# A change to a kernel

A Trainium2 kernel in raw Bass. Each change is traced through the code before it is run; then its result is given, and at the end why.

## The inputs

From the reference program:

~~~python
D_MODEL = 1024
BATCH = 1
SEQ = 512
DEPTH = 2
RG_WIDTH = 1024
RG_BLOCKS = 16
RG_BLOCK_DIM = RG_WIDTH // RG_BLOCKS
CONV_WIDTH = 4
RG_C = 8.0
SB_HEADS = 8
SB_HEAD_DIM = 64
SB_WIDTH = SB_HEADS * SB_HEAD_DIM
FOX_HEADS = 8
FOX_HEAD_DIM = 64
FOX_WIDTH = FOX_HEADS * FOX_HEAD_DIM
N_BRANCHES = 3
D_FF = 2816
Q_BLOCK = 128
N_SUBLAYERS = 3
EPS = 1e-6
IN_SIZES = (RG_WIDTH, RG_WIDTH, 3 * SB_WIDTH, 3 * FOX_WIDTH, FOX_HEADS, N_BRANCHES * D_MODEL)
N_IN = sum(IN_SIZES)
kernel_name = "hybrid_rglru_stickbreak_fox_macaron_adaln"
_drawn_inputs = setup_inputs
def setup_inputs(seed: int = 0) -> dict:
    key = jax.random.key(seed)
    ks = jax.random.split(key, 32)
    f32 = jnp.float32
    L, D = DEPTH, D_MODEL
    def nrm(k, shape, fan_in, mult=1.0):
        return jax.random.normal(k, shape, f32) * (mult * fan_in ** -0.5)
    def gain(k, shape):
        return 1.0 + 0.01 * jax.random.normal(k, shape, f32)
    def small(k, shape):
        return 0.01 * jax.random.normal(k, shape, f32)
    a_c = jax.random.uniform(ks[12], (L, RG_WIDTH), f32, 0.9, 0.999)
    a = a_c ** (1.0 / RG_C)
    rg_lam = jnp.log(a) - jnp.log1p(-a)
    return {
        "x": jax.random.normal(ks[0], (BATCH, SEQ, D), f32),
        "c": jax.random.normal(ks[1], (BATCH, D), f32),
        "ffn1_norm": gain(ks[2], (L, D)),
        "ffn1_w1": nrm(ks[3], (L, D, D_FF), D),
        "ffn1_w3": nrm(ks[4], (L, D, D_FF), D),
        "ffn1_w2": nrm(ks[5], (L, D_FF, D), D_FF),
        "mix_norm": gain(ks[6], (L, D)),
        "w_in": nrm(ks[7], (L, D, N_IN), D),
        "conv_w": nrm(ks[8], (L, CONV_WIDTH, RG_WIDTH), CONV_WIDTH),
        "conv_b": small(ks[9], (L, RG_WIDTH)),
        "rg_wa": nrm(ks[10], (L, RG_BLOCKS, RG_BLOCK_DIM, RG_BLOCK_DIM), RG_BLOCK_DIM),
        "rg_ba": small(ks[11], (L, RG_WIDTH)),
        "rg_wx": nrm(ks[13], (L, RG_BLOCKS, RG_BLOCK_DIM, RG_BLOCK_DIM), RG_BLOCK_DIM),
        "rg_bx": small(ks[14], (L, RG_WIDTH)),
        "rg_lam": rg_lam,
        "fox_bf": jax.random.uniform(ks[15], (L, FOX_HEADS), f32, 2.0, 5.0),
        "merge_b": small(ks[16], (L, N_BRANCHES * D)),
        "w_rg": nrm(ks[17], (L, RG_WIDTH, D), RG_WIDTH),
        "w_sb": nrm(ks[18], (L, SB_WIDTH, D), SB_WIDTH),
        "w_fox": nrm(ks[19], (L, FOX_WIDTH, D), FOX_WIDTH),
        "w_o": nrm(ks[20], (L, D, D), D),
        "ffn2_norm": gain(ks[21], (L, D)),
        "ffn2_w1": nrm(ks[22], (L, D, D_FF), D),
        "ffn2_w3": nrm(ks[23], (L, D, D_FF), D),
        "ffn2_w2": nrm(ks[24], (L, D_FF, D), D_FF),
        "ada_w": nrm(ks[25], (L, D, N_SUBLAYERS * 3 * D), D, 0.1),
        "ada_b": small(ks[26], (L, N_SUBLAYERS * 3 * D)),
        "final_norm": gain(ks[27], (D,)),
        "final_ada_w": nrm(ks[28], (D, 2 * D), D, 0.1),
        "final_ada_b": small(ks[29], (2 * D,)),
    }
def setup_inputs(seed=0):
    import zlib
    import numpy as np
    out = dict(_drawn_inputs(seed))
    spreads = {}
    factors = {'ffn1_norm': 8.0,
     'mix_norm': 7.141,
     'rg_ba': 40.046,
     'rg_bx': 32.16,
     'merge_b': 25.251,
     'ffn2_norm': 27.759,
     'final_norm': 39.027,
     'final_ada_b': 4.052,
     'conv_b': 5.665}
    for name, (base, spread) in spreads.items():
        noise = np.random.default_rng([zlib.crc32(name.encode()), seed]).standard_normal(out[name].shape)
        drawn = base * np.exp(spread * noise) if base else spread * noise
        out[name] = __import__('jax').numpy.asarray(drawn.astype(out[name].dtype))
    for name, factor in factors.items():
        out[name] = (out[name] * factor).astype(out[name].dtype)
    return out
~~~

## The kernel

This version passes the check below. Parts that the changes do not touch are left out, as marked.

~~~python
from contextlib import ExitStack
import concourse.bass as bass
from concourse import mybir
F32 = mybir.dt.float32
F32R = mybir.dt.float32r
ALU = mybir.AluOpType
ACT = mybir.ActivationFunctionType
AX = mybir.AxisListType
P = 128
D = 1024
T = 512
DEPTH = 2
DFF = 2816
KD = D // P
KF = DFF // P
UB = 8
HEADS = 8
PAIRS = HEADS
HD = 64
TT = T // P
EPS = 1e-6
HALF = (slice(0, T // 2), slice(T // 2, T))
NEG = -(2.0 ** 100)
FFN_UNITS = 2 * KF + KF * KD // UB
U_FFN = (0, FFN_UNITS + 88)
U_RG = FFN_UNITS
U_QKV = U_RG + 2 * KD
U_MERGE = U_QKV + 3 * PAIRS
U_WO = U_MERGE + 5 * KD
UNITS = 2 * FFN_UNITS + 88
AHEAD = 3
RAW, RING = 2, 4
assert UNITS % RING == 0 and U_WO + KD == U_FFN[1]
V_NORM1, V_NORM2, V_NORM3 = 0, 8, 16
V_ADAB = 24
V_CONVW = 96
V_CONVB, V_BA, V_BX, V_LAM = 128, 136, 144, 152
V_MERGEB = 160
V_FOXB = 184
NV = 185
SB_AT = [(0, 0), (1, 0), (2, 0), (1, 384)]
FX_AT = [(1, 384), (2, 0), (1, 0), (0, 0)]
CHUNK = [(0, 512), (512, 512), (1024, 256)]
NS = 1280
INSIDE = [n for n in range(KD) if (n + 1) * KF % UB]
TILE_ENDS = len(INSIDE)
QUAD = 32
G0 = 2
class Signal:
    def __init__(self, sem, per_layer, before=0):
        self.sem, self.per_layer, self.before = sem, per_layer, before
    def at(self, l, k):
        assert k + self.before > 0
        return l * self.per_layer + k + self.before
def trunk(nc, w_units, ada_w, vecs, wf, wab, c_rows, x_in, out):
    with ExitStack() as ctx:
        def sb(name, shape, dt=F32):
            return ctx.enter_context(nc.sbuf_tensor(name, shape, dt))
        def sig(name, per_layer=0, before=0):
            return Signal(ctx.enter_context(nc.semaphore(name)), per_layer, before)
        x = sb("x", [P, KD, T])
        h_hi = sb("h_hi", [P, KD, T], F32R)
        h_lo = sb("h_lo", [P, KD, T], F32R)
        raw = [sb(f"raw{i}", [P, UB, P]) for i in range(RAW)]
# ... lines 65 to 78 left out
        one_col = sb("one_col", [P, 1])
# ... lines 80 to 91 left out
        ARENA = 110720
        sb("arena", [P, ARENA // 4])
        def at(name, offset, shape, dt=F32):
            size = 4
            for s in shape[1:]:
                size *= s
            assert offset + size <= ARENA, (name, offset + size)
            return nc.alloc_sbuf_tensor_at(name, shape, dt, offset=base + offset)
# ... lines 100 to 128 left out
        e_f = [at(f"e_f{i}", 81920 + 10240 * i, [P, NS]) for i in range(2)]
        e_lo = [at(f"e_lo{i}", 81920 + 10240 * i, [P, NS], F32R) for i in range(2)]
        e_hi = [at(f"e_hi{i}", 87040 + 10240 * i, [P, NS], F32R) for i in range(2)]
# ... lines 132 to 140 left out
        bank = [ctx.enter_context(nc.psum_tensor(f"bank{i}", [P, T], F32)) for i in range(8)]
        BS = 6
# ... lines 143 to 212 left out
        kl = sig("kl", PAIRS)
        vt_ready = sig("vt_ready", PAIRS)
        vt_done = sig("vt_done", PAIRS)
        vh = sig("vh", PAIRS)
        vl = sig("vl", PAIRS)
        v_zero = sig("v_zero", 2)
        z_done = sig("z_done", 3 * 2 * PAIRS)
        abs_ready = sig("abs_ready", 3 * HEADS)
        exp_ready = sig("exp_ready", HEADS)
        lnp_ready = sig("lnp_ready", HEADS)
        sp_ready = sig("sp_ready", 3 * HEADS)
        sph = sig("sph", HEADS)
        spl = sig("spl", HEADS)
        suf_done = sig("suf_done", 3 * 2 * PAIRS)
        w_ready = sig("w_ready", 3 * HEADS)
        eh = sig("eh", HEADS)
        el = sig("el", HEADS)
        max_ready = sig("max_ready", TT * HEADS)
        p_ready = sig("p_ready", TT * HEADS)
        rs_ready = sig("rs_ready", HEADS)
        pn_ready = sig("pn_ready", TT * HEADS)
        ph = sig("ph", 3 * HEADS)
# ... lines 235 to 245 left out
            def load_unit(l, u, idx=None):
                sp.wait_ge(unit_lo.sem, unit_lo.at(l, u - RAW + 1))
                idx = l * UNITS + u if idx is None else idx
                sp.dma_start(raw[u % RAW][:, :, :], w_units[idx]).then_inc(raw_loaded[u % RAW].sem, 16)
            def load_ada(l, a):
                sp.wait_ge(ada_done.sem, ada_done.at(l, a - 1))
                sp.dma_start(ada[a % 2][:, :], ada_w[l * 72 + a + 16]).then_inc(ada_loaded[a % 2].sem, 16)
# ... lines 253 to 290 left out
        def _(gp):
            def const(i, fn):
                if i:
                    gp.wait_ge(consts.sem, i)
                fn().then_inc(consts.sem, 1)
# ... lines 296 to 306 left out
            def lo(l, u):
                gp.wait_ge(unit_hi.sem, unit_hi.at(l, u + 1))
                s = u % RING
                nc.gpsimd.tensor_tensor(w_lo[s][:, :, :], raw[u % RAW][:, :, :], w_hi[s][:, :, :].bitcast(F32),
                                        ALU.subtract).then_inc(unit_lo.sem, 1)
            def wab_lo_part(l, c):
                gp.wait_ge(wabh.sem, wabh.at(l, c + 1))
                nc.gpsimd.tensor_tensor(wab_lo[c % 2][:, :, :], wab_raw[:, c, :, :],
                                        wab_hi[c % 2][:, :, :].bitcast(F32), ALU.subtract).then_inc(wabl.sem, 1)
            with gp.Fori(0, DEPTH) as l:
                for u in range(UNITS):
# ... lines 318 to 323 left out
        def _(act):
            A = nc.scalar.activation
            def tick(l, u):
                n = u + AHEAD
                slot = n % RAW
                act.wait_ge(raw_loaded[slot].sem, raw_loaded[slot].at(l, 16 * (n // RAW + 1)))
                if n >= RING:
                    act.wait_ge(unit_done.sem, unit_done.at(l, n - RING + 1))
                A(w_hi[n % RING][:, :, :], raw[slot][:, :, :], ACT.Copy).then_inc(unit_hi.sem, 1)
            def square(l, m, n, cols=slice(0, T)):
                if n >= 3:
                    act.wait_ge(sqsum_ready.sem, sqsum_ready.at(l, 8 * m + n - 2))
                A((tmp[n % 2] if n else sqsum)[:, cols], x[:, n, cols], ACT.Square).then_inc(sq_ready.sem, 1)
            def norm(l, m, h):
                act.wait_ge(sumsq.sem, sumsq.at(l, 2 * m + h + 1))
                A(rstd[:, HALF[h]], bank[BS][:, HALF[h]], ACT.Ln, bias=eps_col[:, 0:1], scale=1.0 / D)\
                    .then_inc(ln_ready.sem, 1)
                act.wait_ge(ln_ready.sem, ln_ready.at(l, 2 * m + h + 1))
                A(rstd[:, HALF[h]], rstd[:, HALF[h]], ACT.Exp, scale=-0.5).then_inc(rstd_ready.sem, 1)
# ... lines 343 to 389 left out
            def g_round(l, s, f):
                act.wait_ge(g_ready.sem, g_ready.at(l, s * KF + f + 1))
                A(g_hi[:, f, :], tmp[2 + f % 2][:, :], ACT.Copy).then_inc(gh_ready.sem, 1)
            def rg_1(l, c):
                u = U_RG + 2 * c
                if c % 2:
                    tick(l, u)
                act.wait_ge(unit_done.sem, unit_done.at(l, u + 1))
                if c >= 2:
                    act.wait_ge(ix_ready.sem, ix_ready.at(l, c - 1))
                A(xa[c % 2][:, :], bank[2 * (c % 2)][:, :], ACT.Identity, bias=vec[:, V_CONVB + c:V_CONVB + c + 1],
                  scale=vec[:, V_CONVW + 24 + c:V_CONVW + 25 + c]).then_inc(xa0_ready.sem, 1)
                if c == 0:
                    act.wait_ge(wab_loaded.sem, wab_loaded.at(l, 16))
                if c >= 2:
                    act.wait_ge(gates_done.sem, gates_done.at(l, c - 1))
                A(wab_hi[c % 2][:, :, :], wab_raw[:, c, :, :], ACT.Copy).then_inc(wabh.sem, 1)
                tick(l, u + 1)
                act.wait_ge(unit_done.sem, unit_done.at(l, u + 2))
                if c >= 4:
                    act.wait_ge(yal.sem, yal.at(l, c - 3))
                A(gel[c % 4][:, :], bank[2 * (c % 2) + 1][:, :], ACT.Gelu_apprx_tanh).then_inc(gelu_ready.sem, 1)
            def rg_2(l, c0, nxt):
                both = (c0, c0 + 1)
                tick(l, U_RG + 2 * c0 + 4)
                nc.scalar.preload_act_table_set("sigmoid_and_others")
                for c in both:
                    s, b = c % 2, 4 + 2 * (c % 2)
                    act.wait_ge(gates_done.sem, gates_done.at(l, c + 1))
                    if c >= 2:
                        act.wait_ge(scan_ready.sem, scan_ready.at(l, c - 1))
                    A(gr[s][:, :], bank[b][:, :], ACT.Sigmoid, bias=vec[:, V_BA + c:V_BA + c + 1])\
                        .then_inc(r_ready.sem, 1)
                    A(gi[s][:, :], bank[b + 1][:, :], ACT.Sigmoid, bias=vec[:, V_BX + c:V_BX + c + 1])\
                        .then_inc(i_ready.sem, 1)
                for c in both:
                    if c == 0:
                        act.wait_ge(sp_set.sem, sp_set.at(l, 2))
                    act.wait_ge(r_ready.sem, r_ready.at(l, c + 1))
                    if c >= 2:
                        act.wait_ge(ya_ready.sem, ya_ready.at(l, c - 1))
                    A(gt[c % 2][:, :], gr[c % 2][:, :], ACT.Tanh, scale=pos_sp[:, c:c + 1]).then_inc(t_ready.sem, 1)
                nc.scalar.preload_act_table_set("natural_log_exp_and_others")
                for c in both:
                    act.wait_ge(t_ready.sem, t_ready.at(l, c + 1))
                    A(gr[c % 2][:, :], gr[c % 2][:, :], ACT.Exp, scale=neg_sp[:, c:c + 1]).then_inc(a_ready.sem, 1)
                if c0 == 0:
                    act.wait_ge(fx_step.sem, fx_step.at(l, 1))
                    A(fx_b[:, :], fx_a[:, :], ACT.Abs).then_inc(fx_act.sem, 1)
                    act.wait_ge(fx_act.sem, fx_act.at(l, 1))
                    A(fx_b[:, :], fx_b[:, :], ACT.Exp, scale=-1.0).then_inc(fx_act.sem, 1)
                    act.wait_ge(fx_act.sem, fx_act.at(l, 2))
                    A(fx_b[:, :], fx_b[:, :], ACT.Ln, bias=one_col[0:HEADS, 0:1]).then_inc(fx_act.sem, 1)
                nc.scalar.preload_act_table_set("sqrt_and_others")
                for c in both:
                    act.wait_ge(s_ready.sem, s_ready.at(l, c + 1))
                    A(gt[c % 2][:, :], gt[c % 2][:, :], ACT.Sqrt).then_inc(sqrt_ready.sem, 1)
                nc.scalar.preload_act_table_set(nxt)
            def q_round(l, p):
                u = U_QKV + 3 * p
                if p:
                    tick(l, u)
                act.wait_ge(unit_done.sem, unit_done.at(l, u + 1))
                if p:
                    act.wait_ge(z_done.sem, z_done.at(l, 6 * p))
                A(q_hi[:, :], bank[QKV_BANK(p, 0)][:, :], ACT.Copy, scale=HD ** -0.5).then_inc(qh.sem, 1)
            def k_round(l, p):
                u = U_QKV + 3 * p + 1
                tick(l, u)
                act.wait_ge(unit_done.sem, unit_done.at(l, u + 1))
                A(k_hi[:, :], bank[QKV_BANK(p, 1)][:, :], ACT.Copy).then_inc(kh.sem, 1)
            def v_copy(l, p):
                u = U_QKV + 3 * p + 2
                tick(l, u)
                act.wait_ge(unit_done.sem, unit_done.at(l, u + 1))
                if p:
                    act.wait_ge(vt_done.sem, vt_done.at(l, p))
                A(vt[:, :], bank[QKV_BANK(p, 2)][:, :], ACT.Copy).then_inc(vt_ready.sem, 1)
            def v_round(l, p):
                act.wait_ge(vt_done.sem, vt_done.at(l, p + 1))
                if p:
                    act.wait_ge(pv_head.sem, pv_head.at(l, 2 * p))
                if p == 0:
                    act.wait_ge(v_zero.sem, v_zero.at(l, 1))
                src = bank[7][:, :].rearrange("p (j e d) -> p j e d", j=TT, e=2)
                for e in range(2):
                    i = A(v_hi[:, :, e * (P + HD):e * (P + HD) + HD], src[:, :, e, :], ACT.Copy)
                i.then_inc(vh.sem, 1)
            def sb_1(l, p, e):
                n = 2 * p + e
                if n >= 2:
                    act.wait_ge(pv_head.sem, pv_head.at(l, n - 1))
                for c, (o, w) in enumerate(CHUNK):
                    act.wait_ge(z_done.sem, z_done.at(l, 3 * n + c + 1))
                    A(e_f[e][:, o:o + w], bank[ZB[e][c]][:, 0:w], ACT.Abs).then_inc(abs_ready.sem, 1)
                act.wait_ge(abs_ready.sem, abs_ready.at(l, 3 * n + 3))
                A(e_f[e][:, :], e_f[e][:, :], ACT.Exp, scale=-1.0).then_inc(exp_ready.sem, 1)
                act.wait_ge(exp_ready.sem, exp_ready.at(l, n + 1))
                A(e_f[e][:, :], e_f[e][:, :], ACT.Ln, bias=one_col[:, 0:1]).then_inc(lnp_ready.sem, 1)
            def sb_2(l, p, e):
                n = 2 * p + e
                for c, (o, w) in enumerate(CHUNK):
                    act.wait_ge(suf_done.sem, suf_done.at(l, 3 * n + 3))
                    A(e_f[e][:, o:o + w], bank[ZB[e][c]][:, 0:w], ACT.Exp).then_inc(w_ready.sem, 1)
            def fx_1(l, p, e):
                n = 2 * (p - 4) + e
                act.wait_ge(max_ready.sem, max_ready.at(l, TT * n + TT))
                for i in range(TT):
                    b, o = FX_AT[i]
                    A(e_f[e][:, 512 * b + o:512 * b + o + P * (i + 1)], bank[ZB[e][b]][:, o:o + P * (i + 1)], ACT.Exp,
                      bias=negmax[:, e, i:i + 1], accum_out=psums[:, e, i:i + 1]).then_inc(p_ready.sem, 1)
            def fx_2(l, p, e):
                n = 2 * (p - 4) + e
                act.wait_ge(suf_done.sem, suf_done.at(l, 6 * p + 3 * e + 3))
                for c, (o, w) in enumerate(CHUNK):
                    A(e_hi[e][:, o:o + w], bank[ZB[e][c]][:, 0:w], ACT.Copy).then_inc(ph.sem, 1)
            def y_round(l, p):
                act.wait_ge(pv_head.sem, pv_head.at(l, 2 * p + 2))
                if p == 0:
                    act.wait_ge(yal.sem, yal.at(l, KD))
                A(yb_hi[:, p, :], bank[7][:, :], ACT.Copy).then_inc(ybh.sem, 1)
            def merge(l, n):
                u = U_MERGE + 5 * n
                for g in range(3):
# ... lines 514 to 517 left out
                    A(sg[g][:, :], bank[g][:, :], ACT.Sigmoid,
                      bias=vec[:, V_MERGEB + 8 * g + n:V_MERGEB + 8 * g + n + 1]).then_inc(sg_ready.sem, 1)
                tick(l, u + 3)
                tick(l, u + 4)
# ... lines 522 to 603 left out
            for h in range(2):
                if h:
                    norm(DEPTH, -1, 1)
                for k in range(KD):
                    act.wait_ge(xr_ready.sem, xr_ready.at(DEPTH, 8 * h + k + 1))
                    t = fin[k // 2][:, k % 2, HALF[h]]
                    A(t, t, ACT.Identity, bias=mod[:, k:k + 1], scale=nscale[:, 0, k:k + 1]).then_inc(fin_ready.sem, 1)
        @block.vector
        def _(dve):
            V = nc.vector
            def ada_tile(l, a):
                col = (a + 16) % 72
                dve.wait_ge(ada_loaded[a % 2].sem, ada_loaded[a % 2].at(l, 16 * (a // 2 + 1)))
                V.tensor_tensor_reduce(ada[a % 2][:, :], ada[a % 2][:, :], c_act[:, :], 1.0, 0.0, ALU.mult, ALU.add,
                                       mod[:, col:col + 1]).then_inc(ada_done.sem, 1)
            def mod_bias(l, a1, c0, c1):
                dve.wait_ge(ada_done.sem, ada_done.at(l, a1))
                V.tensor_tensor(mod[:, c0:c1], mod[:, c0:c1], vec[:, V_ADAB + c0:V_ADAB + c1],
                                ALU.add).then_inc(mod_set.sem, 1)
            def scale_col(l, k, vnorm, group):
                dve.wait_ge(mod_set.sem, mod_set.at(l, k))
                V.scalar_tensor_tensor(out=nscale[:, group, :], in0=mod[:, 24 * group + 8:24 * group + 16], scalar=1.0,
                                       in1=vec[:, vnorm:vnorm + 8], op0=ALU.add,
                                       op1=ALU.mult).then_inc(nscale_set.sem, 1)
            def gate_col(l, s, group, half):
                V.tensor_scalar(gatec[:, :], mod[:, 24 * group + 16:24 * group + 24], 1.0, half, ALU.add,
                                ALU.mult).then_inc(gate_set.sem, 1)
                dve.wait_ge(gate_set.sem, gate_set.at(l, s + 1))
            def square_add(l, m, n, cols=slice(0, T), h=0):
                if n == 0:
                    return
                dve.wait_ge(sq_ready.sem, sq_ready.at(l, 9 * m + n + h + 1))
                if n > 1:
                    dve.wait_ge(sqsum_ready.sem, sqsum_ready.at(l, 8 * m + n + h - 1))
                V.tensor_tensor(sqsum[:, cols], sqsum[:, cols], tmp[n % 2][:, cols],
                                ALU.add).then_inc(sqsum_ready.sem, 1)
            def h_tiles(l, m, h):
                dve.wait_ge(rstd_ready.sem, rstd_ready.at(l, 2 * m + h + 1))
                j0 = 16 * (m + 1) + 8 * h
                def rest(k):
                    dve.wait_ge(hf_ready.sem, hf_ready.at(l, j0 + k + 1))
                    V.tensor_tensor(h_lo[:, k, HALF[h]], tmp[2 + k % 2][:, HALF[h]],
                                    h_hi[:, k, HALF[h]].bitcast(F32), ALU.subtract).then_inc(hl_ready.sem, 1)
                for k in range(KD):
                    if k >= 2:
# ... lines 649 to 653 left out
                rest(KD - 1)
            def x_add(bnk, n, cols=slice(0, T)):
                V.scalar_tensor_tensor(out=x[:, n, cols], in0=bnk[:, cols], scalar=gatec[:, n:n + 1], in1=x[:, n, cols],
                                       op0=ALU.mult, op1=ALU.add).then_inc(x_ready.sem, 1)
            def ffn(l, s):
                u0 = U_FFN[s]
                tiles = (lambda u: [u] if u < 56 else []) if s == 0 else (
                    lambda u: [56 + u - 6] if 6 <= u < 22 else [])
                def gl(f):
                    dve.wait_ge(gh_ready.sem, gh_ready.at(l, s * KF + f + 1))
                    V.tensor_tensor(g_lo[:, f, :], tmp[2 + f % 2][:, :], g_hi[:, f, :].bitcast(F32),
                                    ALU.subtract).then_inc(gl_ready.sem, 1)
                for f in range(KF):
                    for u in (2 * f, 2 * f + 1):
# ... lines 668 to 709 left out
            def rg_1(l, c):
                s = c % 2
                dve.wait_ge(xa0_ready.sem, xa0_ready.at(l, c + 1))
                for j in range(3):
                    if j:
                        dve.wait_ge(conv.sem, conv.at(l, 3 * c + j))
                    V.scalar_tensor_tensor(out=xa[s][:, 3 - j:T], in0=bank[2 * s][:, 0:T - 3 + j],
                                           scalar=vec[:, V_CONVW + 8 * j + c:V_CONVW + 8 * j + c + 1],
                                           in1=xa[s][:, 3 - j:T], op0=ALU.mult, op1=ALU.add).then_inc(conv.sem, 1)
                dve.wait_ge(conv.sem, conv.at(l, 3 * c + 3))
                if c >= 2:
                    dve.wait_ge(gates_done.sem, gates_done.at(l, c - 1))
                V.tensor_copy(xa_hi[s][:, :], xa[s][:, :]).then_inc(xah.sem, 1)
                dve.wait_ge(xah.sem, xah.at(l, c + 1))
                V.tensor_tensor(xa_lo[s][:, :], xa[s][:, :], xa_hi[s][:, :].bitcast(F32),
                                ALU.subtract).then_inc(xal.sem, 1)
            def rg_2(l, c0):
                both = (c0, c0 + 1)
                for c in both:
                    dve.wait_ge(i_ready.sem, i_ready.at(l, c + 1))
                    V.tensor_tensor(gi[c % 2][:, :], gi[c % 2][:, :], xa[c % 2][:, :], ALU.mult)\
                        .then_inc(ix_ready.sem, 1)
                for c in both:
                    s = c % 2
                    dve.wait_ge(a_ready.sem, a_ready.at(l, c + 1))
                    V.tensor_tensor(asq[s][:, :], gr[s][:, :], gr[s][:, :], ALU.mult).then_inc(asq_ready.sem, 1)
                    dve.wait_ge(asq_ready.sem, asq_ready.at(l, c + 1))
                    V.scalar_tensor_tensor(out=gt[s][:, :], in0=asq[s][:, :], scalar=1.0, in1=gt[s][:, :], op0=ALU.add,
                                           op1=ALU.mult).then_inc(s_ready.sem, 1)
                for c in both:
                    s, g = c % 2, c % 4
                    dve.wait_ge(ix_ready.sem, ix_ready.at(l, c + 1))
                    dve.wait_ge(sqrt_ready.sem, sqrt_ready.at(l, c + 1))
                    V.tensor_tensor(gi[s][:, :], gt[s][:, :], gi[s][:, :], ALU.mult).then_inc(u_ready.sem, 1)
                    dve.wait_ge(u_ready.sem, u_ready.at(l, c + 1))
                    V.tensor_tensor_scan(gt[s][:, :], gr[s][:, :], gi[s][:, :], 0.0, ALU.mult, ALU.add)\
                        .then_inc(scan_ready.sem, 1)
                    dve.wait_ge(scan_ready.sem, scan_ready.at(l, c + 1))
                    dve.wait_ge(gelu_ready.sem, gelu_ready.at(l, c + 1))
                    V.tensor_tensor(gel[g][:, :], gel[g][:, :], gt[s][:, :], ALU.mult).then_inc(ya_ready.sem, 1)
                    dve.wait_ge(ya_ready.sem, ya_ready.at(l, c + 1))
                    V.tensor_copy(ya_hi[:, c, :], gel[g][:, :]).then_inc(yah.sem, 1)
                    dve.wait_ge(yah.sem, yah.at(l, c + 1))
                    V.tensor_tensor(ya_lo[:, c, :], gel[g][:, :], ya_hi[:, c, :].bitcast(F32),
                                    ALU.subtract).then_inc(yal.sem, 1)
            def softplus_lambda(l):
                n = [0]
                def step(i):
                    i.then_inc(sp_step.sem, 1)
                    n[0] += 1
                    dve.wait_ge(sp_step.sem, sp_step.at(l, n[0]))
# ... lines 761 to 776 left out
                V.scalar_tensor_tensor(out=spc[:, 0, :], in0=spc[:, 4, :], scalar=2.0, in1=spc[:, 5, :],
                                       op0=ALU.mult, op1=ALU.add).then_inc(sp_exp.sem, 1)
                dve.wait_ge(sp_exp.sem, sp_exp.at(l, 2))
                V.tensor_scalar(neg_sp[:, :], spc[:, 0, :], -8.0, None, ALU.mult).then_inc(sp_set.sem, 1)
                V.tensor_scalar(pos_sp[:, :], spc[:, 0, :], 8.0, None, ALU.mult).then_inc(sp_set.sem, 1)
            def forget_1(l):
                dve.wait_ge(foxf_done.sem, foxf_done.at(l, 1))
                b = vec[0:HEADS, V_FOXB:V_FOXB + 1]
                V.tensor_scalar(fx_a[:, :], bank[7][0:HEADS, :], b, None, ALU.add).then_inc(fx_step.sem, 1)
            def forget_2(l):
                dve.wait_ge(fx_act.sem, fx_act.at(l, 1))
                V.memset(decay[:, :].bitcast(F32), 0.0).then_inc(nch.sem, 1)
                V.tensor_scalar(fx_a[:, :], fx_a[:, :], -1.0, 0.0, ALU.mult, ALU.max).then_inc(fx_step.sem, 1)
                dve.wait_ge(fx_step.sem, fx_step.at(l, 2))
                dve.wait_ge(fx_act.sem, fx_act.at(l, 3))
                V.tensor_tensor_scan(fx_c[:, :], fx_a[:, :], fx_b[:, :], 0.0, ALU.add, ALU.add)\
                    .then_inc(fx_step.sem, 1)
                dve.wait_ge(fx_step.sem, fx_step.at(l, 3))
                dve.wait_ge(nch.sem, nch.at(l, 1))
                V.tensor_copy(decay[0:HEADS, :], fx_c[:, :]).then_inc(nch.sem, 1)
                dve.wait_ge(nch.sem, nch.at(l, 2))
                V.tensor_tensor(decay[QUAD:QUAD + HEADS, :], fx_c[:, :], decay[0:HEADS, :].bitcast(F32),
                                ALU.subtract).then_inc(ncl.sem, 1)
            def q_rest(l, p):
                dve.wait_ge(qh.sem, qh.at(l, p + 1))
                V.scalar_tensor_tensor(out=q_lo[:, :], in0=bank[QKV_BANK(p, 0)][:, :], scalar=HD ** -0.5,
                                       in1=q_hi[:, :].bitcast(F32), op0=ALU.mult,
                                       op1=ALU.subtract).then_inc(ql.sem, 1)
            def k_rest(l, p):
                dve.wait_ge(kh.sem, kh.at(l, p + 1))
                V.tensor_tensor(k_lo[:, :], bank[QKV_BANK(p, 1)][:, :], k_hi[:, :].bitcast(F32),
                                ALU.subtract).then_inc(kl.sem, 1)
            def v_rest(l, p):
                if p == 0:
                    dve.wait_ge(v_zero.sem, v_zero.at(l, 2))
                dve.wait_ge(vh.sem, vh.at(l, p + 1))
                src = bank[7][:, :].rearrange("p (j e d) -> p j e d", j=TT, e=2)
                for e in range(2):
                    o = e * (P + HD)
                    i = V.tensor_tensor(v_lo[:, :, o:o + HD], src[:, :, e, :], v_hi[:, :, o:o + HD].bitcast(F32),
                                        ALU.subtract)
                i.then_inc(vl.sem, 1)
            def sb_softplus(l, p, e):
                n = 2 * p + e
                dve.wait_ge(lnp_ready.sem, lnp_ready.at(l, n + 1))
                for c, (o, w) in enumerate(CHUNK):
                    V.scalar_tensor_tensor(out=e_f[e][:, o:o + w], in0=bank[ZB[e][c]][:, 0:w], scalar=0.0,
                                           in1=e_f[e][:, o:o + w], op0=ALU.max,
                                           op1=ALU.add).then_inc(sp_ready.sem, 1)
                dve.wait_ge(sp_ready.sem, sp_ready.at(l, 3 * n + 3))
                V.tensor_copy(e_hi[e][:, :], e_f[e][:, :]).then_inc(sph.sem, 1)
                dve.wait_ge(sph.sem, sph.at(l, n + 1))
                V.tensor_tensor(e_lo[e][:, :], e_f[e][:, :], e_hi[e][:, :].bitcast(F32),
                                ALU.subtract).then_inc(spl.sem, 1)
            def sb_split(l, p, e):
                n = 2 * p + e
                dve.wait_ge(w_ready.sem, w_ready.at(l, 3 * n + 3))
                V.tensor_copy(e_hi[e][:, :], e_f[e][:, :]).then_inc(eh.sem, 1)
                dve.wait_ge(eh.sem, eh.at(l, n + 1))
                V.tensor_tensor(e_lo[e][:, :], e_f[e][:, :], e_hi[e][:, :].bitcast(F32),
                                ALU.subtract).then_inc(el.sem, 1)
            def fx_max(l, p, e):
                n = 2 * (p - 4) + e
                dve.wait_ge(pv_head.sem, pv_head.at(l, 2 * p + e - 1))
                dve.wait_ge(z_done.sem, z_done.at(l, 6 * p + 3 * e + 3))
                for i in range(TT):
                    b, o = FX_AT[i]
                    V.tensor_reduce(negmax[:, e, i:i + 1], bank[ZB[e][b]][:, o:o + P * (i + 1)], AX.X, ALU.max,
                                    negate=True).then_inc(max_ready.sem, 1)
            def fx_norm(l, p, e):
                n = 2 * (p - 4) + e
                dve.wait_ge(p_ready.sem, p_ready.at(l, TT * n + TT))
                V.reciprocal(rsums[:, e, :], psums[:, e, :]).then_inc(rs_ready.sem, 1)
                dve.wait_ge(rs_ready.sem, rs_ready.at(l, n + 1))
                for i in range(TT):
                    b, o = FX_AT[i]
                    t = e_f[e][:, 512 * b + o:512 * b + o + P * (i + 1)]
                    V.tensor_scalar(t, t, rsums[:, e, i:i + 1], None, ALU.mult).then_inc(pn_ready.sem, 1)
            def fx_split(l, p, e):
                n = 2 * (p - 4) + e
                for c, (o, w) in enumerate(CHUNK):
                    dve.wait_ge(ph.sem, ph.at(l, 3 * n + c + 1))
                    V.tensor_tensor(e_lo[e][:, o:o + w], bank[ZB[e][c]][:, 0:w], e_hi[e][:, o:o + w].bitcast(F32),
                                    ALU.subtract).then_inc(pl.sem, 1)
            def y_rest(l, p):
                dve.wait_ge(ybh.sem, ybh.at(l, p + 1))
                V.tensor_tensor(yb_lo[:, p, :], bank[7][:, :], yb_hi[:, p, :].bitcast(F32),
                                ALU.subtract).then_inc(ybl.sem, 1)
            def merge(l, n):
                u = U_MERGE + 5 * n
                m0 = 5 * n
# ... lines 868 to 875 left out
                dve.wait_ge(mx_step.sem, mx_step.at(l, m0 + 2))
                V.tensor_tensor(mx[:, :], mx[:, :], sg[1][:, :], ALU.add).then_inc(mx_step.sem, 1)
                dve.wait_ge(mx_step.sem, mx_step.at(l, m0 + 4))
                V.tensor_tensor(mx[:, :], mx[:, :], sg[2][:, :], ALU.add).then_inc(mx_step.sem, 1)
                dve.wait_ge(mxh.sem, mxh.at(l, n + 1))
                V.tensor_tensor(mx_lo[:, n, :], mx[:, :], mx_hi[:, n, :].bitcast(F32),
                                ALU.subtract).then_inc(mxl.sem, 1)
            V.memset(eps_col[:, :], EPS).then_inc(consts_v.sem, 1)
            V.memset(one_col[:, :], 1.0).then_inc(consts_v.sem, 1)
            dve.wait_ge(silu_c.sem, 1)
            dve.wait_ge(vec_loaded.sem, 16)
            def ada_tile_0(a):
                g, i = divmod(a, G0)
                dve.wait_ge(ada0_loaded[g].sem, 16)
                V.tensor_tensor_reduce(ada0[g][:, i, :], ada0[g][:, i, :], c_act[:, :], 1.0, 0.0, ALU.mult, ALU.add,
                                       mod[:, a:a + 1]).then_inc(ada_done.sem, 1)
# ... lines 892 to 901 left out
            with dve.Fori(0, DEPTH) as l:
# ... lines 903 to 907 left out
                dve.wait_ge(wfh.sem, wfh.at(l, 1))
                V.tensor_tensor(wf_lo[:, :, :], wf_raw[:, :, :], wf_hi[:, :, :].bitcast(F32),
                                ALU.subtract).then_inc(wfl.sem, 1)
                softplus_lambda(l)
                for c in range(0, KD, 2):
                    rg_1(l, c)
                    rg_1(l, c + 1)
                    if c == 0:
                        forget_1(l)
                    rg_2(l, c)
                    if c == 0:
                        forget_2(l)
                q_rest(l, 0)
                k_rest(l, 0)
                V.memset(v_hi[:, :, :].bitcast(F32), 0.0).then_inc(v_zero.sem, 1)
                V.memset(v_lo[:, :, :].bitcast(F32), 0.0).then_inc(v_zero.sem, 1)
                for p in range(PAIRS):
                    if p < 4:
                        v_rest(l, p)
                        sb_softplus(l, p, 0)
                        sb_softplus(l, p, 1)
# ... lines 929 to 963 left out
        def _(pe):
            def mm3(o, wh, wl, xh, xl, start, stop):
                nc.tensor.matmul(o, wh, xh, start=start, stop=False, skip_group_check=True)
                nc.tensor.matmul(o, wh, xl, start=False, stop=False, skip_group_check=True)
                return nc.tensor.matmul(o, wl, xh, start=False, stop=stop, skip_group_check=True)
            def unit(l, u, bnk, hi, lo):
                s = u % RING
                pe.wait_ge(unit_lo.sem, unit_lo.at(l, u + 1))
                for k in range(KD):
                    i = mm3(bnk, w_hi[s][:, k, :], w_lo[s][:, k, :], hi[:, k, :], lo[:, k, :], k == 0, k == KD - 1)
                i.then_inc(unit_done.sem, 1)
            def pair(l, u, b0, b1, hi, lo, ready=None):
                pe.wait_ge(unit_lo.sem, unit_lo.at(l, u + 2))
                for k in range(KD):
                    if ready:
                        pe.wait_ge(ready.sem, ready.at(l, k + 1))
                    for j, b in ((0, b0), (1, b1)):
                        s = (u + j) % RING
                        i = mm3(bank[b][:, :], w_hi[s][:, k, :], w_lo[s][:, k, :], hi[:, k, :], lo[:, k, :], k == 0,
                                k == KD - 1)
                        if k == KD - 1:
                            i.then_inc(unit_done.sem, 1)
# ... lines 986 to 1009 left out
            def sum_squares(l, m, h):
                pe.wait_ge(sqsum_ready.sem, sqsum_ready.at(l, 8 * m + 7 + h))
                if h:
                    pe.wait_ge(ln_ready.sem, ln_ready.at(l, 2 * m + 1))
                nc.tensor.matmul(bank[BS][:, HALF[h]], ones_r[:, :].bitcast(F32), sqsum[:, HALF[h]], start=h == 0,
                                 stop=True, skip_group_check=True).then_inc(sumsq.sem, 1)
# ... lines 1016 to 1052 left out
            def gates(l, c):
                pe.wait_ge(xal.sem, xal.at(l, c + 1))
                pe.wait_ge(wabl.sem, wabl.at(l, c + 1))
                if c == 1:
                    pe.wait_ge(fx_step.sem, fx_step.at(l, 1))
                if c >= 2:
                    pe.wait_ge(i_ready.sem, i_ready.at(l, c - 1))
                for j in range(2):
                    i = mm3(bank[4 + 2 * (c % 2) + j][:, :], wab_hi[c % 2][:, j, :], wab_lo[c % 2][:, j, :],
                            xa_hi[c % 2][:, :], xa_lo[c % 2][:, :], True, True)
                i.then_inc(gates_done.sem, 1)
            def scores(l, p, e):
# ... lines 1065 to 1073 left out
                    pe.wait_ge(ql.sem, ql.at(l, p + 1))
                    pe.wait_ge(kl.sem, kl.at(l, p + 1))
                if p == 4 and e == 0:
                    pe.wait_ge(ncl.sem, ncl.at(l, 1))
                if p >= 1:
                    if p <= 4:
                        pe.wait_ge(w_ready.sem, w_ready.at(l, 3 * (n - 2) + 3))
                    else:
                        pe.wait_ge(pl.sem, pl.at(l, 3 * (n - 8 - 2) + 3))
                order = [0, 1, 3, 2] if p < 4 else [3, 2, 0, 1]
                for i in order:
                    b, o = (SB_AT if p < 4 else FX_AT)[i]
                    begins = o == 0
                    if p < 4:
                        w = T - P * i
                        dst = bank[ZB[e][b]][:, o:o + w]
                        mm3(dst, k_hi[r, P * i:P * i + P], k_lo[r, P * i:P * i + P], q_hi[r, P * i:T],
                            q_lo[r, P * i:T], begins, False)
                        last = nc.tensor.matmul(dst[:, 0:P], ident_r[:, :], mask_sb[:, :], start=False, stop=False,
# ... lines 1093 to 1097 left out
                        mm3(dst, q_hi[r, P * i:P * i + P], q_lo[r, P * i:P * i + P], k_hi[r, 0:w], k_lo[r, 0:w],
                            begins, False)
                        nc.tensor.matmul(dst, pick[:, h:h + 1].to_broadcast([P, P]), decay[:, 0:w], start=False,
                                         stop=False, skip_group_check=True)
                        last = nc.tensor.matmul(dst[:, P * i:w], ident_r[:, :], mask_fx[:, :], start=False,
                                                stop=False, skip_group_check=True)
                    if (b == 0) or (b == 2) or o == 384:
                        last.then_inc(z_done.sem, 1)
            def suffix(l, p, e):
                pe.wait_ge(spl.sem, spl.at(l, 2 * p + e + 1))
                for i in (0, 1, 3, 2):
                    b, o = SB_AT[i]
                    for j in range(i, TT):
                        bj, oj = SB_AT[j]
                        w = T - P * j
                        dst = bank[ZB[e][b]][:, o + P * (j - i):o + P * (j - i) + w]
                        for src in (e_hi[e], e_lo[e]):
                            last = nc.tensor.matmul(dst, (ntri_r if i == j else nones_r)[:, :],
                                                    src[:, 512 * bj + oj:512 * bj + oj + w], start=False,
                                                    stop=False, skip_group_check=True)
                    if i != 1:
                        last.then_inc(suf_done.sem, 1)
            def turn(l, p, e):
                pe.wait_ge(pn_ready.sem, pn_ready.at(l, TT * (2 * (p - 4) + e) + TT))
                for j in (0, 1, 3, 2):
                    b, o = SB_AT[j]
                    for i in range(j, TT):
                        bi, oi = FX_AT[i]
                        src = 512 * bi + oi + P * j
                        last = nc.tensor.transpose(bank[ZB[e][b]][:, o + P * (i - j):o + P * (i - j) + P],
                                                   e_f[e][:, src:src + P], ident[:, :])
                    if j != 1:
                        last.then_inc(suf_done.sem, 1)
            def values(l, p, e):
                if e == 0:
# ... lines 1133 to 1144 left out
            def turn_v(l, p):
                pe.wait_ge(vt_ready.sem, vt_ready.at(l, p + 1))
                if p:
                    pe.wait_ge(ybl.sem, ybl.at(l, p))
                for j in range(TT):
                    i = nc.tensor.transpose(bank[7][:, P * j:P * j + P], vt[:, P * j:P * j + P], ident[:, :])
                i.then_inc(vt_done.sem, 1)
            def qkv(l, p, j):
                if p == 0:
                    if j == 1:
                        pe.wait_ge(gelu_ready.sem, gelu_ready.at(l, KD - 1))
                    else:
                        pe.wait_ge(conv.sem, conv.at(l, 3 * (KD - 1 + j // 2)))
                else:
                    pe.wait_ge((vt_ready, ql, kl)[j].sem, (vt_ready, ql, kl)[j].at(l, p + (0 if j == 0 else 1)))
                unit(l, U_QKV + 3 * p + j, bank[QKV_BANK(p, j)][:, :], h_hi, h_lo)
            pe.wait_ge(consts_v.sem, 10)
            sum_squares(0, -1, 0)
            with pe.Fori(0, DEPTH) as l:
# ... lines 1164 to 1182 left out
                qkv(l, 0, 2)
                for p in range(PAIRS):
                    nxt = p + 1 < PAIRS
                    middle = suffix if p < 4 else turn
                    scores(l, p, 0)
                    scores(l, p, 1)
                    turn_v(l, p)
                    if nxt:
                        qkv(l, p + 1, 0)
                    middle(l, p, 0)
                    middle(l, p, 1)
                    if nxt:
                        qkv(l, p + 1, 1)
                    values(l, p, 0)
                    values(l, p, 1)
                    if nxt:
                        qkv(l, p + 1, 2)
                pe.wait_ge(pl.sem, pl.at(l, 3 * HEADS))
                for n in range(KD):
                    u = U_MERGE + 5 * n
                    for g in range(3):
                        if n:
                            pe.wait_ge(sg_ready.sem, sg_ready.at(l, 3 * n - 2 + g))
                        unit(l, u + g, bank[g][:, :], h_hi, h_lo)
                    if n == 0:
                        pe.wait_ge(yal.sem, yal.at(l, KD))
                    if n:
                        pe.wait_ge(mx_step.sem, mx_step.at(l, 5 * n))
                    unit(l, u + 3, bank[3][:, :], ya_hi, ya_lo)
                    if n == 0:
                        pe.wait_ge(ybl.sem, ybl.at(l, PAIRS))
                    s = (u + 4) % RING
                    pe.wait_ge(unit_lo.sem, unit_lo.at(l, u + 5))
# ... lines 1216 to 1237 left out
ZB = [(4, 5, 6), (1, 2, 3)]
def QKV_BANK(p, j):
    return j if p == 0 else 0
def WO_BANK(n):
    return n % 4
# ... lines 1243 to 1245 left out
    def cols(w):
        k, n = w.shape
        return w.reshape(k // P, P, n // P, P).transpose(2, 1, 0, 3)
# ... lines 1249 to 1251 left out
        def ffn(u, w1, w3, w2):
            units[u:u + 2 * KF:2] = cols(w1)
            units[u + 1:u + 2 * KF:2] = cols(w3)
            d = cols(w2).transpose(0, 2, 1, 3).reshape(-1, UB, P, P)
            units[u + 2 * KF:u + FFN_UNITS] = d.transpose(0, 2, 1, 3)
# ... lines 1257 to 1274 left out
    def rows(w):
        return w.T.reshape(-1, P, w.shape[0])
    ada_w = np.concatenate([rows(g["ada_w"][l]) for l in range(DEPTH)] + [rows(g["final_ada_w"])])
    vecs = np.zeros((DEPTH + 1, P, NV), np.float32)
    def put(l, c, v):
        v = v.reshape(-1, P).T
        vecs[l, :, c:c + v.shape[1]] = v
# ... lines 1282 to 1301 left out
def kernel(**inputs):
    import numpy as np
    import concourse.bacc as bacc
    from concourse.bass_utils import run_bass_kernel_spmd
    nc = bacc.Bacc("TRN2", target_bir_lowering=False, num_devices=1)
    arrays = {k: np.ascontiguousarray(v) for k, v in _layout(inputs).items()}
    args = {k: nc.dram_tensor(k, v.shape, mybir.dt.from_np(v.dtype), kind="ExternalInput").ap()
            for k, v in arrays.items()}
    y = nc.dram_tensor("y", (KD, P, T), F32, kind="ExternalOutput").ap()
    trunk(nc, out=y, **args)
    r = run_bass_kernel_spmd(nc, [arrays], core_ids=[0])
    return np.ascontiguousarray(r.results[0]["y"].reshape(D, T).T).reshape(1, T, D)
~~~

## The check

Each version is built for the chip and then run in the instruction-level simulator with its race detector on. The run must end, and the outputs must be finite and agree with the reference within bounds. A version can fail by a data race, a semaphore race, a deadlock, NaN or inf, wrong values, a read of memory that it has not written, or a refusal by the build. The simulator fills memory that was never written with NaN and refuses most reads of bytes that still belong to an earlier tile.

## Change 1, to the kernel above

~~~diff
--- before.py
+++ after.py
@@ -42,6 +42,8 @@
 FX_AT = [(1, 384), (2, 0), (1, 0), (0, 0)]
 CHUNK = [(0, 512), (512, 512), (1024, 256)]
 NS = 1280
+SB_ORDER = (1, 2, 0)
+PART = [slice(512, NS), slice(0, 512)]
 INSIDE = [n for n in range(KD) if (n + 1) * KF % UB]
 TILE_ENDS = len(INSIDE)
 QUAD = 32
@@ -219,10 +221,8 @@
         z_done = sig("z_done", 3 * 2 * PAIRS)
         abs_ready = sig("abs_ready", 3 * HEADS)
         exp_ready = sig("exp_ready", HEADS)
-        lnp_ready = sig("lnp_ready", HEADS)
-        sp_ready = sig("sp_ready", 3 * HEADS)
-        sph = sig("sph", HEADS)
-        spl = sig("spl", HEADS)
+        lnp_ready = sig("lnp_ready", 2 * HEADS)
+        softplus = sig("softplus", 7 * HEADS)
         suf_done = sig("suf_done", 3 * 2 * PAIRS)
         w_ready = sig("w_ready", 3 * HEADS)
         eh = sig("eh", HEADS)
@@ -479,17 +479,20 @@
                 n = 2 * p + e
                 if n >= 2:
                     act.wait_ge(pv_head.sem, pv_head.at(l, n - 1))
-                for c, (o, w) in enumerate(CHUNK):
-                    act.wait_ge(z_done.sem, z_done.at(l, 3 * n + c + 1))
+                for i, c in enumerate(SB_ORDER):
+                    o, w = CHUNK[c]
+                    act.wait_ge(z_done.sem, z_done.at(l, 3 * n + i + 1))
                     A(e_f[e][:, o:o + w], bank[ZB[e][c]][:, 0:w], ACT.Abs).then_inc(abs_ready.sem, 1)
                 act.wait_ge(abs_ready.sem, abs_ready.at(l, 3 * n + 3))
                 A(e_f[e][:, :], e_f[e][:, :], ACT.Exp, scale=-1.0).then_inc(exp_ready.sem, 1)
                 act.wait_ge(exp_ready.sem, exp_ready.at(l, n + 1))
-                A(e_f[e][:, :], e_f[e][:, :], ACT.Ln, bias=one_col[:, 0:1]).then_inc(lnp_ready.sem, 1)
+                for part in PART:
+                    A(e_f[e][:, part], e_f[e][:, part], ACT.Ln, bias=one_col[:, 0:1]).then_inc(lnp_ready.sem, 1)
             def sb_2(l, p, e):
                 n = 2 * p + e
-                for c, (o, w) in enumerate(CHUNK):
-                    act.wait_ge(suf_done.sem, suf_done.at(l, 3 * n + 3))
+                for i, c in enumerate((2, 1, 0)):
+                    o, w = CHUNK[c]
+                    act.wait_ge(suf_done.sem, suf_done.at(l, 3 * n + i + 1))
                     A(e_f[e][:, o:o + w], bank[ZB[e][c]][:, 0:w], ACT.Exp).then_inc(w_ready.sem, 1)
             def fx_1(l, p, e):
                 n = 2 * (p - 4) + e
@@ -818,16 +821,19 @@
                 i.then_inc(vl.sem, 1)
             def sb_softplus(l, p, e):
                 n = 2 * p + e
-                dve.wait_ge(lnp_ready.sem, lnp_ready.at(l, n + 1))
-                for c, (o, w) in enumerate(CHUNK):
-                    V.scalar_tensor_tensor(out=e_f[e][:, o:o + w], in0=bank[ZB[e][c]][:, 0:w], scalar=0.0,
-                                           in1=e_f[e][:, o:o + w], op0=ALU.max,
-                                           op1=ALU.add).then_inc(sp_ready.sem, 1)
-                dve.wait_ge(sp_ready.sem, sp_ready.at(l, 3 * n + 3))
-                V.tensor_copy(e_hi[e][:, :], e_f[e][:, :]).then_inc(sph.sem, 1)
-                dve.wait_ge(sph.sem, sph.at(l, n + 1))
-                V.tensor_tensor(e_lo[e][:, :], e_f[e][:, :], e_hi[e][:, :].bitcast(F32),
-                                ALU.subtract).then_inc(spl.sem, 1)
+                for h, part in enumerate(PART):
+                    dve.wait_ge(lnp_ready.sem, lnp_ready.at(l, 2 * n + h + 1))
+                    for c in ((1, 2), (0,))[h]:
+                        o, w = CHUNK[c]
+                        V.scalar_tensor_tensor(out=e_f[e][:, o:o + w], in0=bank[ZB[e][c]][:, 0:w], scalar=0.0,
+                                               in1=e_f[e][:, o:o + w], op0=ALU.max,
+                                               op1=ALU.add).then_inc(softplus.sem, 1)
+                    done = 7 * n + (2, 5)[h]
+                    dve.wait_ge(softplus.sem, softplus.at(l, done))
+                    V.tensor_copy(e_hi[e][:, part], e_f[e][:, part]).then_inc(softplus.sem, 1)
+                    dve.wait_ge(softplus.sem, softplus.at(l, done + 1))
+                    V.tensor_tensor(e_lo[e][:, part], e_f[e][:, part], e_hi[e][:, part].bitcast(F32),
+                                    ALU.subtract).then_inc(softplus.sem, 1)
             def sb_split(l, p, e):
                 n = 2 * p + e
                 dve.wait_ge(w_ready.sem, w_ready.at(l, 3 * n + 3))
@@ -914,9 +920,9 @@
                     rg_1(l, c + 1)
                     if c == 0:
                         forget_1(l)
+                    if c == 2:
+                        forget_2(l)
                     rg_2(l, c)
-                    if c == 0:
-                        forget_2(l)
                 q_rest(l, 0)
                 k_rest(l, 0)
                 V.memset(v_hi[:, :, :].bitcast(F32), 0.0).then_inc(v_zero.sem, 1)
@@ -1080,7 +1086,7 @@
                         pe.wait_ge(w_ready.sem, w_ready.at(l, 3 * (n - 2) + 3))
                     else:
                         pe.wait_ge(pl.sem, pl.at(l, 3 * (n - 8 - 2) + 3))
-                order = [0, 1, 3, 2] if p < 4 else [3, 2, 0, 1]
+                order = [1, 3, 2, 0] if p < 4 else [3, 2, 0, 1]
                 for i in order:
                     b, o = (SB_AT if p < 4 else FX_AT)[i]
                     begins = o == 0
@@ -1104,9 +1110,12 @@
                     if (b == 0) or (b == 2) or o == 384:
                         last.then_inc(z_done.sem, 1)
             def suffix(l, p, e):
-                pe.wait_ge(spl.sem, spl.at(l, 2 * p + e + 1))
-                for i in (0, 1, 3, 2):
+                for i in (3, 2, 1, 0):
                     b, o = SB_AT[i]
+                    if i == 3:
+                        pe.wait_ge(softplus.sem, softplus.at(l, 7 * (2 * p + e) + 4))
+                    if i == 0:
+                        pe.wait_ge(softplus.sem, softplus.at(l, 7 * (2 * p + e) + 7))
                     for j in range(i, TT):
                         bj, oj = SB_AT[j]
                         w = T - P * j
@@ -1115,7 +1124,7 @@
                             last = nc.tensor.matmul(dst, (ntri_r if i == j else nones_r)[:, :],
                                                     src[:, 512 * bj + oj:512 * bj + oj + w], start=False,
                                                     stop=False, skip_group_check=True)
-                    if i != 1:
+                    if i != 3:
                         last.then_inc(suf_done.sem, 1)
             def turn(l, p, e):
                 pe.wait_ge(pn_ready.sem, pn_ready.at(l, TT * (2 * (p - 4) + e) + TT))
@@ -1189,6 +1198,8 @@
                     turn_v(l, p)
                     if nxt:
                         qkv(l, p + 1, 0)
+                    else:
+                        unit(l, U_MERGE, bank[0][:, :], h_hi, h_lo)
                     middle(l, p, 0)
                     middle(l, p, 1)
                     if nxt:
@@ -1203,7 +1214,8 @@
                     for g in range(3):
                         if n:
                             pe.wait_ge(sg_ready.sem, sg_ready.at(l, 3 * n - 2 + g))
-                        unit(l, u + g, bank[g][:, :], h_hi, h_lo)
+                        if n or g:
+                            unit(l, u + g, bank[g][:, :], h_hi, h_lo)
                     if n == 0:
                         pe.wait_ge(yal.sem, yal.at(l, KD))
                     if n:
~~~

### Trace

1. Hunks in order.
- Constants: `SB_ORDER = (1, 2, 0)`, `PART = [512:1280, 0:512]`.
- Signals: `lnp_ready` becomes 2 per head, `softplus` is 7 per head; `sp_ready`, `sph` and `spl` go.
- `sb_1`: Abs in `SB_ORDER`, and Ln in two parts over `e_f`.
- `sb_2`: chunks in order 2, 1, 0, each waiting for `suf_done` 3n+i+1 instead of 3n+3.
- `sb_softplus`: two halves over `e_f`, `e_hi`, `e_lo` and the `ZB` banks.
- `forget_2`: moves from after `rg_2(0)` to just before `rg_2(2)`.
- `scores`: order [1, 3, 2, 0] for p < 4.
- `suffix`: order (3, 2, 1, 0), two waits, `suf_done` unless i is 3.
- `unit(l, U_MERGE, ...)` into bank 0 moves into pair 7, and the merge loop skips n = g = 0.

2. `scores`, p < 4. `SB_AT` places i=1 at (1,0), i=3 at (1,384), i=2 at (2,0), i=0 at (0,0). The increment condition `(b == 0) or (b == 2) or o == 384` skips i=1, then fires for i=3 (bank index 1 complete), i=2 (index 2) and i=0 (index 0). The order of increments is 1, 2, 0, as in `SB_ORDER`, so Abs of chunk 1 waits for 3n+1, chunk 2 for 3n+2, chunk 0 for 3n+3. Does i=3 accumulate onto stale bits? `begins` is true for i=1, which goes first in that bank, and i=3 has start False with columns 384 to 511 cleared. The Trainium skill's PSUM page says `first_mm` clears the bits of the whole bank, so i=3 overwrites first and then adds. Closed.

3. `sb_1` and `sb_softplus`. For head 0, Ln of [512:1280] gives `lnp_ready` 1 and Ln of [0:512] gives 2. The vector engine waits for 2n+h+1 = 1, does chunks 1 and 2 (`softplus` 1, 2), waits for 2, copies (3), waits for 3, subtracts (4). For h=1 it waits for `lnp_ready` 2, does chunk 0 (5), waits for 5, copies (6), subtracts (7). For n=7 the values run from 50 to 56 = 7*8, the per-layer total. All increments come from one FIFO engine, so no other increment can meet a wait. While Ln writes columns 0 to 511, the vector engine works on 512 to 1279: disjoint. Closed.

4. Aliases. `e_f[i]` and `e_lo[i]` both sit at `81920 + 10240 * i`, each 1280*4 = 5120 bytes, and `e_hi[i]` starts 5120 bytes later at 87040. So `e_lo` is the same bytes as `e_f`. The subtraction `e_lo = e_f - e_hi` is an elementwise overwrite in place with identical patterns. Any later write to `e_f` must follow every PE read of `e_lo` on those columns.

5. `suffix`, reads. The wait at i=3 for 7n+4 covers columns 512 to 1279. i=3 reads j=3: 512+384 = 896 to 1023. i=2 reads j=2 at 1024 to 1279 and j=3. i=1 reads j=1 at 512 to 895, j=2 at 1024 to 1279 and j=3. These lie in part 0. i=0 additionally reads j=0 at 0 to 511 and waits for 7n+7 first. Writes to index-1 and index-2 banks follow the vector reads counted 1 and 2; the vector's chunk-0 read is in another bank. The read-after-write side closes.

6. `suf_done` counts. `if i != 3` fires after i=2 (bank index 2 complete), i=1 (index 1 complete, i=3 included since matmuls complete in program order), and i=0 (index 0). `sb_2` takes c = 2, 1, 0 on counts 1, 2, 3, so the PSUM side agrees.

7. Is the write of `sb_2` ordered after the reads of `e_lo`? Take n=0. Chunk 2 waits `suf_done.at(l, 3 * n + i + 1)` = 1, which follows i=2 only, then runs `A(e_f[e][:, o:o + w], ...ACT.Exp)` with o=1024, w=256: bytes of `e_lo[0][:, 1024:1280]`. After that increment, PE still runs i=1 with j=2, whose `src` loop over `(e_hi[e], e_lo[e])` reads `e_lo[0][:, 1024:1280]`, and i=0 with j=2 reads it again. Chunk 1 on count 2 writes columns 512 to 1023 while i=0 reads `e_lo` there for j=1 and j=3. Only chunk 0, on count 3, comes after all reads. Formerly every chunk waited for 3n+3, which covered the whole suffix.

8. Could something else order them? In `suffix` the later waits are on `softplus`, which the vector engine raises without reference to `sb_2`, so PE is not held ahead of the Exp and Exp is not held behind i=1 and i=0. The scalar loop's sequence of calls is among omitted lines; only a call such as `k_round(p+1)`, whose unit follows both suffixes on PE, placed before `sb_2` could order it by accident. That would make the staged waits pointless. Nothing printed does it. The engines are separate streams ordered only through semaphores, as the Trainium skill's architecture page states. The finding stands: write-after-read race on `e_lo`/`e_f`, and possibly wrong sums as a consequence.

9. `forget_2`. It waits `fx_act` 1 and 3, raised in the scalar `rg_2` with c0 = 0; the vector `rg_2(0)` needs only the scalar results of that same call. `fx_step` 2 and 3 still come from `forget_2` itself, and `ncl` is needed only at p=4. No wait cycle appears. The offsets of `fx_*` are not printed, so aliasing there is not settled.

10. Early `unit(l, U_MERGE)`. Bank 0 held q, k, v of pair 7; `turn_v(l, 7)` waits `vt_ready` 8, after the last read of v, and the q and k readers were waited for through `ql` and `kl`. Scores use banks 1 to 6 and values bank 7. `tick(U_QKV + 21)` rounds unit U_MERGE, so its weights are under way before the scalar engine waits on pair 7. `unit_done` order stays U_QKV+23, U_MERGE, U_MERGE+1, as `if n or g` skips exactly the moved one. Closed.

11. Forecast. The only fault found is step 7: the Exp of chunk 2 overwrites `e_lo` columns which suffix rows 1 and 0 are still to read. It occurs with the first head of the stick-breaking branch and needs no special schedule for the detector to see two unordered accesses. Hidden scalar ordering is the sole remaining doubt. A data race is expected.

Verdict before the run: it fails with a data race (chance of passing: 4 in 100).

### Result

The version read memory that it had not written, or went out of bounds.

~~~text
RuntimeError: Attempt to read data for sbuf tensor e_lo0_106 (id: 101) accessed memory that's potentially conflicting with
  - e_f0_104 (line 101, 
~~~

## Trying a fix

Step 7: `e_lo0` is the suffix operand and `e_f0` the Exp output on its bytes; the message is cut after line 101. Rows 1 and 0 still read columns released at counts 1 and 2. `sb_2` must wait for 3n+3, as `fx_2` does; no row order releases them sooner.

~~~diff
--- before.py
+++ after.py
@@ -491,7 +491,7 @@
             def sb_2(l, p, e):
                 n = 2 * p + e
-                for i, c in enumerate((2, 1, 0)):
+                act.wait_ge(suf_done.sem, suf_done.at(l, 3 * n + 3))
+                for c in (2, 1, 0):
                     o, w = CHUNK[c]
-                    act.wait_ge(suf_done.sem, suf_done.at(l, 3 * n + i + 1))
                     A(e_f[e][:, o:o + w], bank[ZB[e][c]][:, 0:w], ACT.Exp).then_inc(w_ready.sem, 1)
             def fx_1(l, p, e):
~~~

Count 3n+3 comes with row 0, the last matmul of the head's suffix, so every suffix read of `e_lo` precedes the three Exps. All increments and totals stay the same, and the vector engine's halves do not depend on `sb_2`, so no cycle arises. The split softplus, the early suffix rows, the moved `forget_2` and the early merge unit remain. The main doubts are hidden aliases of the `fx_*` tensors and an overlap record coarser than columns. Chance of passing: 85 in 100.

The patched version passed the check.

The run confirms that waiting for 3n+3 in `sb_2` cures the fault; the patched version was not run on a chip. The staged release of the Exps is given up. "no row order releases them sooner" is false: in order 0, 1, 2, 3, columns 1024 to 1279 and their bank are free after row 2. That order would give up the suffix's early start. The `fx_*` aliases stay unprinted.

## Why change 1 failed

The deciding rule is the code's aliasing together with the checker's ownership rule: most reads under one name of bytes last written under another are refused. Before the change, the wait of each chunk for `3 * n + 3` kept every Exp behind the head's last suffix read of `e_lo`; with the staged counts, the Exps of chunks 2 and 1 could overwrite columns that later rows still read.

A chip could be harmed too, because the engines are ordered only by semaphores, and late rows could sum exponentials stored over the remainders in `e_lo`. That was not run.

The trace in hindsight. Steps 4 and 7 found the right bytes, wait and order. The false step is 11: "A data race is expected." It assumed that the overlap would be reported as two unordered accesses. The two accesses go through different tensors made by `alloc_sbuf_tensor_at`, and the check "refuses most reads of bytes that still belong to an earlier tile". Asking under which name the overwritten bytes are next read would have shown it. Step 9 also says too much: the vector `rg_2(0)` waits for `gelu_ready` as well, which the scalar `rg_1` raises, not the scalar `rg_2`. And step 11 calls the hidden scalar ordering "the sole remaining doubt", though step 9 had left the aliasing of the `fx_*` tensors open. Neither slip bears on this failure.

Step 8 left open that a call among the omitted lines, placed before `sb_2`, might order the accesses; the failure, and the pass once `sb_2` alone was changed, settle that doubt.

To carry over. When a wait is split into staged counts ahead of a write, check that each count follows the last read of those bytes under every aliased name. If the later read uses another tensor's name, this simulator can report a conflicting-tensor read instead of a race.
